# A change to a kernel

A Trainium2 kernel in raw Bass. Each change is traced through the code before it is run; then its result is given, and at the end why.

## The inputs

From the reference program:

~~~python
D_MODEL = 1024
BATCH = 1
SEQ = 512
DEPTH = 2
N_MIXERS = 2
N_HEADS = 8
QK_NOPE_DIM = 128
QK_ROPE_DIM = 64
V_HEAD_DIM = 128
Q_LORA_RANK = 512
KV_LORA_RANK = 256
ROPE_THETA = 10000.0
Q_BLOCK = 128
POOL_WINDOWS = (2, 4, 8, 16)
N_POOL_GROUPS = len(POOL_WINDOWS)
POOL_GROUP_DIM = D_MODEL // N_POOL_GROUPS
D_FF_DENSE = 2688
N_EXPERTS = 8
TOP_K = 2
D_FF_EXPERT = 1344
MOE_BLOCK = 256
RMS_EPS = 1e-6
N_MLA_LAYERS = (DEPTH + 1) // 2
N_POOL_LAYERS = DEPTH // 2
kernel_name = "hybrid_mla_pool_moe_decoder"
_drawn_inputs = setup_inputs
def setup_inputs(seed: int = 0) -> dict:
    key = jax.random.key(seed)
    ks = iter(jax.random.split(key, 32))
    def w(shape, fan_in):
        return jax.random.normal(next(ks), shape, jnp.float32) * (fan_in ** -0.5)
    def gain(shape):
        return 1.0 + 0.05 * jax.random.normal(next(ks), shape, jnp.float32)
    LA, LB = N_MLA_LAYERS, N_POOL_LAYERS
    x = jax.random.normal(next(ks), (BATCH, SEQ, D_MODEL), jnp.float32)
    positions = (jnp.arange(SEQ, dtype=jnp.int32)[None, :]
                 + jax.random.randint(next(ks), (BATCH, 1), 0, 1024, dtype=jnp.int32))
    return {
        "x": x,
        "positions": positions,
        "attn_norm": gain((DEPTH, D_MODEL)),
        "ffn_norm": gain((DEPTH, D_MODEL)),
        "mla_w_down": w((LA, D_MODEL, Q_LORA_RANK + KV_LORA_RANK + QK_ROPE_DIM), D_MODEL),
        "mla_q_norm": gain((LA, Q_LORA_RANK)),
        "mla_w_uq": w((LA, Q_LORA_RANK, N_HEADS * (QK_NOPE_DIM + QK_ROPE_DIM)), Q_LORA_RANK),
        "mla_kv_norm": gain((LA, KV_LORA_RANK)),
        "mla_w_ukv": w((LA, KV_LORA_RANK, N_HEADS * (QK_NOPE_DIM + V_HEAD_DIM)), KV_LORA_RANK),
        "mla_w_o": w((LA, N_HEADS * V_HEAD_DIM, D_MODEL), N_HEADS * V_HEAD_DIM),
        "pool_w": w((LB, N_POOL_GROUPS, POOL_GROUP_DIM, POOL_GROUP_DIM), POOL_GROUP_DIM),
        "pool_scale": gain((LB, D_MODEL)),
        "ffn_w_gate": w((LA, D_MODEL, D_FF_DENSE), D_MODEL),
        "ffn_w_up": w((LA, D_MODEL, D_FF_DENSE), D_MODEL),
        "ffn_w_down": w((LA, D_FF_DENSE, D_MODEL), D_FF_DENSE),
        "moe_router": w((LB, D_MODEL, N_EXPERTS), D_MODEL),
        "moe_w_gate": w((LB, N_EXPERTS, D_MODEL, D_FF_EXPERT), D_MODEL),
        "moe_w_up": w((LB, N_EXPERTS, D_MODEL, D_FF_EXPERT), D_MODEL),
        "moe_w_down": w((LB, N_EXPERTS, D_FF_EXPERT, D_MODEL), D_FF_EXPERT),
        "final_norm": gain((D_MODEL,)),
    }
def setup_inputs(seed=0):
    import zlib
    import numpy as np
    out = dict(_drawn_inputs(seed))
    spreads = {}
    factors = {'mla_q_norm': 2.741}
    for name, (base, spread) in spreads.items():
        noise = np.random.default_rng([zlib.crc32(name.encode()), seed]).standard_normal(out[name].shape)
        drawn = base * np.exp(spread * noise) if base else spread * noise
        out[name] = __import__('jax').numpy.asarray(drawn.astype(out[name].dtype))
    for name, factor in factors.items():
        out[name] = (out[name] * factor).astype(out[name].dtype)
    return out
~~~

## The kernel

This version passes the check below. Parts that the changes do not touch are left out, as marked.

~~~python
from contextlib import ExitStack
import concourse.bass as bass
import numpy as np
from concourse import mybir
F32 = mybir.dt.float32
F32R = mybir.dt.float32r
BF16 = mybir.dt.bfloat16
I32 = mybir.dt.int32
ACT = mybir.ActivationFunctionType
ALU = mybir.AluOpType
AX = mybir.AxisListType
P = 128
D = 1024
S = 512
T = S // P
# ... lines 16 to 19 left out
VD = 128
# ... lines 21 to 41 left out
JMAX = E + 2 * S // (C + 1) + 1
# ... lines 43 to 71 left out
class plan_weights:
    def __init__(self):
        self.at = {}
        flat = []
        def add(name, slots, stages, twice=()):
            for j, (slot, stage) in enumerate(zip(slots, stages)):
# ... lines 78 to 87 left out
        last, uses, seen = {}, [0] * STAGES, {}
        for n, (place, slot, stage, dmas) in enumerate(flat):
# ... lines 90 to 113 left out
def trunk(nc, a, out):
    plan = plan_weights()
    with ExitStack() as ctx:
# ... lines 117 to 121 left out
        def over(name, shape, host, at=0, dt=F32R):
            return nc.alloc_sbuf_tensor_at(name, shape, dt, offset=base[host] + 4 * at)
        def sem(name):
            return ctx.enter_context(nc.semaphore(name))
        bank = [ctx.enter_context(nc.psum_tensor(f"bank{b}", [P, 512], F32)) for b in range(8)]
# ... lines 127 to 129 left out
        big_hi = sb("big_hi", [P, 8 * S], F32R)
        big_lo = sb("big_lo", [P, 8 * S], F32R)
        act_hi_mem = sb("act_hi_mem", [P, 6 * S], F32R)
        act_lo_mem = sb("act_lo_mem", [P, 6 * S], F32R)
        h = sb("h", [P, T, D])
        scratch = sb("scratch", [P, 9216])
# ... lines 136 to 144 left out
        krT = sb("krT", [P, S])
        qr_now = sb("qr_now", [P, S])
# ... lines 147 to 152 left out
        row_sum = sb("row_sum", [P, 8])
        row_inv = sb("row_inv", [P, 8])
        picked = sb("picked", [P, T, E], BF16)
        gate0 = sb("gate0", [P, T])
        gate1 = sb("gate1", [P, T])
        dest = sb("dest", [P, 2 * T], I32)
        table = sb("table", [1, 32], I32)
        from_y = sb("from_y", [P, 2 * T], I32)
        gate_y = sb("gate_y", [P, 2 * T])
        slot_vals = sb("slot_vals", [P, T, 4])
        slot_info = sb("slot_info", [P, 2])
        slot_at = sb("slot_at", [P, 2], I32)
        posi = sb("posi", [P, T], I32)
        iota_e = sb("iota_e", [P, E])
        iota_j = sb("iota_j", [1, NJ])
        qn_hi, qn_lo, kn_hi, kn_lo = (over(name, [P, 2, S], "h", 2 * S * n)
# ... lines 169 to 174 stand in the diff
            ("big_lo", 2 * UNIT * n) for n in range(2)]
        hi_home = [("w_hi", 2 * UNIT * n) for n in range(4)] + [("big_hi", 2 * UNIT * n) for n in range(2)]
        u_raw = [over(f"u_raw{n}", [P, 2 * UNIT], host, at, F32) for n, (host, at) in enumerate(raw_home)]
        u_lo = [over(f"u_lo{n}", [P, 2 * UNIT], host, at) for n, (host, at) in enumerate(raw_home)]
        u_hi = [over(f"u_hi{n}", [P, 2 * UNIT], host, at) for n, (host, at) in enumerate(hi_home)]
        nx_hi = over("nx_hi", [P, KD, P], "act_hi_mem")
        nx_lo = over("nx_lo", [P, KD, P], "act_lo_mem")
        na_hi = [over(f"na_hi{n}", [P, 4, P], "act_hi_mem", 1024 + 512 * n) for n in range(2)]
        na_lo = [over(f"na_lo{n}", [P, 4, P], "act_lo_mem", 1024 + 512 * n) for n in range(2)]
        na_full = [over(f"na_full{n}", [P, 4, P], "act_hi_mem", 1024 + 512 * n, F32) for n in range(2)]
        na_silu = over("na_silu", [P, 512], "act_hi_mem", 2048, F32)
        na_nat = over("na_nat", [P, 512], "act_hi_mem", 2560, F32)
        n_y = over("n_y", [P, D], "act_lo_mem", 2048, F32)
        stage_first = (n_y, over("stage_hi", [P, D], "act_hi_mem", 2048, F32))
        slot_of = over("slot_of", [P, T, P], "act_hi_mem", 2048, F32)
        late = over("late", [P, 16 * T], "act_lo_mem", 2048, F32)
        gain_last = over("gain_last", [P, D], "krT", 0, F32)
        hnT_hi, hnT_lo = (m[:, :].rearrange("p (k s) -> p k s", k=8) for m in (big_hi, big_lo))
        oT_hi, oT_lo, zT_hi, zT_lo = hnT_hi, hnT_lo, hnT_hi, hnT_lo
        cqT_hi, cqT_lo = (m[:, 0:4 * S].rearrange("p (k s) -> p k s", k=4) for m in (act_hi_mem, act_lo_mem))
        ckvT_hi, ckvT_lo = (m[:, 4 * S:6 * S].rearrange("p (k s) -> p k s", k=2) for m in (act_hi_mem, act_lo_mem))
        f_hi, f_lo = (m[:, 0:FG * S].rearrange("p (k s) -> p k s", k=FG) for m in (act_hi_mem, act_lo_mem))
        def view(at, n, k=None):
            v = scratch[:, at:at + n]
            return v if k is None else v.rearrange("p (k n) -> p k n", k=k)
        xn = view(0, T * D, T)
        zero_rows = scratch[:, 0:D]
        cn = view(5120, 1792, 2)
        krope_tmp = view(6912, 128, 2)
        gain_c = view(7040, QR + KVR)
        freq = view(5120, ROPE // 2)
        posf = view(5152, T)
# ... lines 207 to 218 stand in the diff
        pscale = view(6144, 1024)
        logitsT = qr_now[0:E, :]
        iota_c = cos_t[:, :, :].rearrange("p t n -> p (t n)")[:, 0:C]
        chosen_x = view(4096, T * C, T)
        route = view(6144, 1024)
        band_first = view(7168, 4 * (P + WMAX), 4)
        rows_banks = ((6, 7), (4, 5))
        x_groups = ((1, 0, 3), (7, 3, 6), (3, 6, 8))
        yn = scratch[0:CH, 2048:4096].rearrange("p (k n) -> p k n", k=2)
        xg = scratch[0:CH, 4096:6144].rearrange("p (k n) -> p k n", k=2)
        yT = view(6144, KD * C, KD)
        xT = view(6144 + KD * C, KD * C, KD)
        e_silu = krT[:, 0:2 * C].rearrange("p (k n) -> p k n", k=2)
        e_act = qr_now[:, 0:2 * C].rearrange("p (k n) -> p k n", k=2)
        e_up = e_silu[:, 1, :]
        y_in = view(0, 6 * D, 6)
        slot_h, slot_a = (view((6 + n) * D, D) for n in range(2))
        slot_y = y_in[:, 2, :]
        n_x = view(4096, D)
# ... lines 238 to 262 left out
        hbuf = nc.dram_tensor("hbuf", (S, D), F32, kind="Internal").ap()
# ... lines 264 to 300 left out
        c_std = sem("c_std")
        c_ready = sem("c_ready")
        cT_done = sem("cT_done")
        cT_hi = sem("cT_hi")
        cT_lo = sem("cT_lo")
        down_freed = sem("down_freed")
        rope_done = sem("rope_done")
        rope_turned = sem("rope_turned")
        rope_hi = sem("rope_hi")
        rope_ready = sem("rope_ready")
        q2_done = sem("q2_done")
        q2_ready = sem("q2_ready")
        q_done = sem("q_done")
        k_done = sem("k_done")
        v_done = sem("v_done")
        q_hi = sem("q_hi")
        q_lo = sem("q_lo")
# ... lines 318 to 323 stand in the diff
        inv_ready = sem("inv_ready")
        probs_ready = sem("probs_ready")
        pT_done = sem("pT_done")
        pT_act = sem("pT_act")
        pT_dve = sem("pT_dve")
        pv_done = sem("pv_done")
        o_hi = sem("o_hi")
        o_lo = sem("o_lo")
        wo_done = sem("wo_done")
        wo_freed = sem("wo_freed")
        h_attn = sem("h_attn")
        gu_done = sem("gu_done")
        silu_ready = sem("silu_ready")
        prod_ready = sem("prod_ready")
        act_hi = sem("act_hi")
        act_lo = sem("act_lo")
        ffn_done = sem("ffn_done")
# ... lines 341 to 404 left out
        def _(sp):
# ... lines 406 to 440 left out
            with sp.Fori(0, FI) as i:
                for j in range(FG):
                    for q, w in enumerate((f_gate, f_up)):
# ... lines 444 to 449 left out
            def wide_unit(u, e):
                raw, sem_ = u_raw[u % RAWS], w_landed(u)
                for p, pair in enumerate(W_GU):
                    if u in pair:
                        k = 4 * pair.index(u)
                        for q, m in enumerate((m_gate, m_up)):
# ... lines 456 to 458 left out
                if u == W_EDGE:
                    for q, m in enumerate((m_gate, m_up)):
# ... lines 461 to 472 left out
            for u in range(3):
                wide_unit(u, slice(0, 1))
            sp.wait_ge(ffn_done, 8 * FI)
            for u in (3, 4):
                wide_unit(u, slice(0, 1))
# ... lines 478 to 483 left out
            for u in range(5, RAWS):
                wide_unit(u, slice(0, 1))
# ... lines 486 to 501 left out
            def unit(u, e, n):
# ... lines 503 to 508 left out
                for f in range(3):
                    w = NCOL[f]
                    if GU_AT[f] <= at < GU_END[f]:
                        k = 2 * (at - GU_AT[f])
                        for q, m in enumerate((m_gate, m_up)):
# ... lines 514 to 545 left out
        def _(pool):
# ... lines 547 to 566 left out
            g.iota(slot_vals[:, :, :], [[P, T], [0, 4]], base=-S, channel_multiplier=1, allow_small_or_imprecise_dtypes=True
# ... lines 568 to 570 left out
            for n, w in enumerate(WINDOWS):
# ... lines 572 to 576 left out
            for n, w in enumerate(WINDOWS):
# ... lines 578 to 586 left out
            for n, w in enumerate(WINDOWS):
# ... lines 588 to 592 left out
                link(g.tensor_tensor(band[:, n, 0:P], band[:, n, 0:P], ident[:, :], ALU.subtract))
                link(g.tensor_tensor(band0[:, n, :], band0[:, n, :], ident[:, 0:WMAX], ALU.subtract))
            pool.sem_inc(consts_ready, 1)
            pool.wait_ge(pv_done, H)
            pool.wait_ge(pT_dve, H)
# ... lines 598 to 658 left out
            def slot_rows(n):
                dst, src, rows = ((slot_h, hbuf, S), (slot_a, ybuf, JMAX * C))[n]
# ... lines 661 to 691 left out
            pool.indirect_dma_start(out=out[0], out_offset=bass.IndirectOffsetOnAxis(ap=slot_at[:, 0:1], axis=0),
                                    in_=slot_a, in_offset=None, bounds_check=S - 1, oob_is_err=False).then_inc(slot_stored, 16)
        @block.scalar
        def _(act):
# ... lines 696 to 701 left out
            def split(name, j, i=0, job=0, n=UNIT, parts=P):
                st, sl = plan.stage(name, j), plan.slot(name, j, i)
                act.wait_ge(landed[st], plan.landed(name, j, i, job))
                s.copy(w_hi[0:parts, sl, 0:n], stage(st)[0:parts, 0:n]).then_inc(weight_hi, 1)
# ... lines 706 to 708 left out
            def norm_hi(q, t, banks=(0, 1)):
                act.wait_ge(xnT_done, q + 1)
                for b in range(2):
                    last = s.copy(hnT_hi[:, 4 * b:4 * b + 4, t * P:(t + 1) * P],
# ... lines 713 to 734 left out
            def c_hi(t):
                act.wait_ge(cT_done, t + 1)
                tok = slice(t * P, (t + 1) * P)
                s.copy(cqT_hi[:, :, tok], bank[2][:, :].rearrange("p (k n) -> p k n", k=4))
                s.copy(kr_hi[:, tok], bank[3][:, 2 * P:3 * P])
                s.copy(ckvT_hi[:, :, tok], bank[3][:, 0:2 * P].rearrange("p (k n) -> p k n", k=2)).then_inc(cT_hi, 1)
            x_std(0)
            for b, (signal, count, done) in enumerate(((first_rows, 2, first_rows), (xnT_done, 1, xnT_hi))):
                act.wait_ge(signal, count)
                s.copy(hnT_hi[:, 4 * b:4 * b + 4, 0:P], bank[b][:, :].rearrange("p (k n) -> p k n", k=4)).then_inc(done, 1)
# ... lines 745 to 756 left out
            s.activation(sin_t[:, :, 0:32], trig_arg[:, 2], ACT.Sin).then_inc(trig_done, 1)
            c_std_of(0)
            norm_hi(2, 2)
            norm_hi(3, 3)
            c_hi(0)
            c_std_of(1)
            c_hi(1)
            c_std_of(2)
            for j, (name, n) in enumerate((("rope", 0), ("rope", 1), ("pair", 0))):
                act.wait_ge(down_freed, j + 1)
                split(name, n)
            def q_out(pair, hd):
                act.wait_ge(q_done, 2 * pair + (hd + 1))
                s.mul(qn_hi[:, hd, :], bank[4][:, :], SCALE).then_inc(q_hi, 1)
            def k_out(pair, hd):
                act.wait_ge(k_done, 2 * pair + (hd + 1))
                s.copy(kn_hi[:, hd, :], bank[5][:, :]).then_inc(k_hi, 1)
# ... lines 774 to 779 stand in the diff
            c_hi(2)
            c_std_of(3)
            split("pair", 1)
            rope_q_hi(0)
            c_hi(3)
            for t in range(1, T):
                rope_q_hi(t)
# ... lines 787 to 792 stand in the diff
            q_out(0, 1)
            k_out(0, 1)
            def attention(pair, more, between):
                def exps(hd):
                    for qb in range(T):
                        if pair == 0 and hd == 0 and qb == T - 2:
                            q2_out(0, 1)
                        n = (qb + 1) * P
                        at = qb * (qb + 1) // 2 * P
                        col = 4 * hd + qb
                        act.wait_ge(max_ready, pair * 8 + col + 1)
                        s.activation(probs[:, hd, at:at + n], bank[qb][:, 0:n], ACT.Exp, bias=neg_max[:, col:col + 1],
# ... lines 805 to 812 stand in the diff
                exps(0)
                between(0)
                if more:
                    q_out(pair + 1, 0)
                turned(0)
                if more:
                    k_out(pair + 1, 0)
# ... lines 820 to 825 stand in the diff
                turned(1)
                if more:
                    k_out(pair + 1, 1)
# ... lines 829 to 834 stand in the diff
                    if 1 <= place <= 2:
                        act.wait_ge(q_done, pair * 2 + 2)
                        act.wait_ge(k_done, pair * 2 + 2)
                        split("pair", place - 1, pair + 2)
                return between
            for pair in range(H // 2 - 2):
                attention(pair, True, next_pair(pair))
            attention(H // 2 - 2, True, lambda place: [split("wo", k) for k in ((0,), (1,), (2, 3), (4,))[place]])
            act.wait_ge(k_done, H)
            attention(H // 2 - 1, False, lambda place: [split("wo", k) for k in ((5,), (6, 7), (), ())[place]])
            def ffn_split(j):
                act.wait_ge(wo_freed, 5 + j)
                split("ffn", j)
            for t in range(T):
                if t == T - 1:
                    ffn_split(0)
                    norm_hi(T + 2, 2)
# ... lines 852 to 859 left out
            def ffn_act(i, j):
# ... lines 861 to 863 left out
                s.copy(f_hi[:, j, :], f_act[:, j % 2, :]).then_inc(act_hi, 1)
# ... lines 865 to 883 left out
            for d in range(KD):
                act.wait_ge(z_done, d + 1)
                s.copy(zT_hi[:, d, :], bank[d][:, :]).then_inc(z_hi, 1)
            def rows_T(t):
                act.wait_ge(xnT_done, 2 * T + t + 1)
                s.copy(xnT[t % 2][:, 0:4, :], bank[rows_banks[t % 2][0]][:, :].rearrange("p (k n) -> p k n", k=4)).then_inc(xnT_hi, 1)
# ... lines 890 to 900 left out
            for n, (b, k0, k1) in enumerate(x_groups):
                act.wait_ge(xT_done, n + 1)
                s.copy(xT[:, k0:k1, :], bank[b][:, 0:(k1 - k0) * C].rearrange("p (k n) -> p k n", n=C)).then_inc(xT_ready, 1)
# ... lines 904 to 906 left out
            def unit_hi(u, n):
# ... lines 908 to 910 left out
                s.copy(u_hi[u % HIS][0:rows, 0:size], u_raw[u % RAWS][0:rows, 0:size]).then_inc(n_hi, 1)
            def expert_job(job, final=False):
# ... lines 913 to 928 left out
                s.copy(e_up[0:FTAIL, :], bank[0][FTAIL:P, 0:C]).then_inc(silu_ready, 1)
                if final:
                    act.wait_ge(xT_done, job + 4)
                    for b, k0, k1 in ((1, 0, 3), (7, 3, 6), (3, 6, 8)):
                        last = s.copy(nx_hi[:, k0:k1, :],
# ... lines 934 to 936 left out
                for b, k0, k1 in ((4, 0, 3), (5, 3, 6), (6, 6, 8)):
# ... lines 938 to 941 left out
                    last = s.copy(yT[:, k0:k1, :], bank[b][:, 0:(k1 - k0) * C].rearrange("p (k n) -> p k n", n=C))
# ... lines 943 to 947 left out
                for b in range(2):
                    last = s.copy(yn[:, 0, b * 512:b * 512 + 512], bank[4 + b][0:CH, :])
# ... lines 950 to 962 left out
            def narrow_job(n, final=False):
# ... lines 964 to 968 left out
                def act_hi_out(f):
                    act.wait_ge(n_turned, n * 3 + (f + 1))
                    if f < 2:
                        s.copy(na_hi[f][:, :, :], bank[6][:, :].rearrange("p (c n) -> p c n", c=4)).then_inc(n_act_hi, 1)
                    else:
                        s.copy(na_hi[0][:, 0:2, :], bank[6][:, 0:2 * P].rearrange("p (c n) -> p c n", c=2))
                        s.copy(na_hi[0][0:FTAIL, 2, :], bank[6][0:FTAIL, 2 * P:3 * P]).then_inc(n_act_hi, 1)
                def act_out(f):
                    act.wait_ge(n_turned, n * 3 + (f + 1))
                    if f < 2:
                        s.copy(na_full[f][:, :, :], bank[6][:, :].rearrange("p (c n) -> p c n", c=4)).then_inc(n_act_hi, 1)
                    else:
                        s.copy(na_full[0][:, 0:2, :], bank[6][:, 0:2 * P].rearrange("p (c n) -> p c n", c=2))
                        s.copy(na_full[0][0:FTAIL, 2, :], bank[6][0:FTAIL, 2 * P:3 * P]).then_inc(n_act_hi, 1)
# ... lines 983 to 1013 left out
                for b in range(2):
                    last = s.copy(nx_hi[:, 4 * b:4 * b + 4, :], bank[2 + b][:, :].rearrange("p (k n) -> p k n", k=4))
# ... lines 1016 to 1021 left out
                s.copy(n_y[:, 0:512], bank[4][:, :]).then_inc(n_y_left, 1)
# ... lines 1023 to 1037 left out
        def _(pe):
            t_ = nc.tensor
            def mm3(dst, st_hi, st_lo, mv_hi, mv_lo, start, stop, check=False):
                t_.matmul(dst, st_lo, mv_hi, start=start, stop=False, skip_group_check=check)
                t_.matmul(dst, st_hi, mv_lo, start=False, stop=False, skip_group_check=check)
                return t_.matmul(dst, st_hi, mv_hi, start=False, stop=stop, skip_group_check=check)
# ... lines 1044 to 1046 left out
            def transposes(src, banks):
                for k in range(8):
                    last = t_.transpose(bank[banks[k // 4]][:, k % 4 * P:k % 4 * P + P], src[:, k * P:(k + 1) * P], ident[:, :])
# ... lines 1050 to 1056 left out
            def tok(t):
                return slice(t * P, (t + 1) * P)
# ... lines 1059 to 1077 left out
            def latents_T(t):
# ... lines 1079 to 1081 left out
                for k in range(7):
                    last = t_.transpose(bank[2 + k // 4][:, k % 4 * P:k % 4 * P + P], cn[:, t % 2, k * P:(k + 1) * P],
                                        ident[:, :])
                last.then_inc(cT_done, 1)
            def keep_clock(b, count):
                for _ in range(count):
                    t_.matmul(bank[b][:, 0:P], ident[:, :], ident[:, :], start=True, stop=True)
# ... lines 1089 to 1091 left out
            for b, (signal, done) in enumerate(((first_rows, first_rows), (xn_ready, xnT_done))):
                pe.wait_ge(signal, 1)
                for k in range(4 * b, 4 * b + 4):
                    last = t_.transpose(bank[b][:, k % 4 * P:k % 4 * P + P], xn[:, 0, k * P:(k + 1) * P], ident[:, :])
# ... lines 1096 to 1103 left out
            def rope_q(t):
# ... lines 1105 to 1107 left out
                for k in range(4):
                    sl = weights("rope", k // 2)
                    at = slice(k % 2 * 512, k % 2 * 512 + 512)
# ... lines 1111 to 1113 left out
            def q2_T(pair, hd):
                pe.wait_ge(q_lo, 2 * pair + hd + 1)
                for t in range(T):
                    both = rotated[t][:, pair * 2 + hd].rearrange("p two n -> p (two n)").bitcast(F32)
                    last = t_.transpose(bank[4][:, tok(t)], both, ident[:, :])
# ... lines 1119 to 1140 left out
            def values(pair, blocks):
                if pair and blocks[0] == 0:
                    pe.wait_ge(v_ready, 2 * pair)
# ... lines 1144 to 1149 left out
                if blocks[-1] == T - 1:
                    last.then_inc(v_done, 1)
# ... lines 1152 to 1162 left out
            pe.wait_ge(rope_ready, T)
# ... lines 1164 to 1166 left out
            def attention(pair, filler):
                def scores(hd):
                    pe.wait_ge(k_lo, pair * 2 + hd + 1)
                    pe.wait_ge(q2_ready, pair * 2 + hd + 1)
                    for qb in range(T):
                        if qb == T - 1:
                            pe.wait_ge(o_lo, pair * 2 + hd + 1)
                        dst, n = bank[qb], (qb + 1) * P
                        mm3(dst[:, 0:n], qn_hi[:, hd, tok(qb)], qn_lo[:, hd, tok(qb)], kn_hi[:, hd, 0:n], kn_lo[:, hd, 0:n],
                            True, False)
                        t_.matmul(dst[:, 0:n], q2[:, hd, tok(qb)], kr_lo[:, 0:n], start=False, stop=False)
                        t_.matmul(dst[:, 0:n], q2[:, hd, tok(qb)], kr_hi[:, 0:n], start=False, stop=True
                                  ).then_inc(scores_done, 1)
                def turn(hd):
                    for qb in range(T):
                        pe.wait_ge(probs_ready, pair * 8 + 4 * hd + qb + 1)
                        at = qb * (qb + 1) // 2 * P
                        for kb in range(qb + 1):
                            col = (qb - kb) * P + (256 if kb == 3 else 0)
                            last = t_.transpose(bank[min(kb, 2)][:, col:col + P],
# ... lines 1187 to 1198 stand in the diff
                    filler(2 * hd)
                    turn(hd)
                    filler(2 * hd + 1)
                    head_out(hd)
            def next_pair(pair):
                def filler(place):
                    if place == 0:
                        if pair == 0:
                            q2_T(0, 1)
                        values(pair + 1, (0, 1))
                        q_head(pair + 1, 0)
                    elif place == 1:
                        k_head(pair + 1, 0)
                        q2_T(pair + 1, 0)
                    elif place == 2:
                        values(pair + 1, (2, 3))
# ... lines 1215 to 1221 left out
            def wo_part(t, k):
                sl = weights("wo", k)
                for half in range(2):
                    at = slice(512 * half, 512 * half + 512)
# ... lines 1226 to 1231 left out
            def first_heads(place):
                if place == 2:
                    pe.wait_ge(v_ready, H)
# ... lines 1235 to 1258 left out
            def first_tiles():
                for half in range(2):
                    at = slice(256 * half, 256 * half + 256)
# ... lines 1262 to 1273 left out
            def ffn(i, first=False):
# ... lines 1275 to 1286 left out
                def down_tile(t, j, half):
                    at = slice(512 * half, 512 * half + 512)
# ... lines 1289 to 1307 left out
            for t, d in [(t, d) for half in range(2) for t in range(2) for d in range(4 * half, 4 * half + 4)] + [
# ... lines 1309 to 1315 left out
                last = t_.matmul(bank[d][:, t * P:t * P + n], xn[:, t, d * P:(d + 1) * P], bands,
# ... lines 1317 to 1337 left out
            def logits(t):
                pe.wait_ge(xnT_hi, 2 * T + t + 1)
                pe.wait_ge(xnT_lo, 2 * T + t + 1)
                for k in range(KD):
                    last = t_.matmul(bank[2 + t // (T - 1)][0:E, tok(t)], router[:, k, :], xnT[t % 2][:, k, :],
# ... lines 1343 to 1363 left out
            for t in range(T):
                last = t_.transpose(bank[2][:, t * E:(t + 1) * E], logitsT[:, tok(t)], ident[0:E, 0:E])
# ... lines 1366 to 1368 left out
            for t in range(T):
                for c in range(t + 1):
                    last = t_.matmul(bank[5][:, t * E:(t + 1) * E], (before_b if c == t else ones_b)[:, :], picked[:, c, :],
                                     start=c == 0, stop=c == t)
            for c in range(T):
                last = t_.matmul(bank[5][:, T * E:(T + 1) * E], ones_b[:, :], picked[:, c, :], start=c == 0, stop=c == T - 1)
# ... lines 1375 to 1377 left out
            def first_x():
                for k in range(KD):
                    b, k0 = x_banks[k // 3]
                    at = (k - k0) * C
                    for t in range(T):
                        if k == 0:
                            pe.wait_ge(sel_ready, t + 1)
                        last = t_.matmul(bank[b][:, at:at + C], xn[:, t, k * P:(k + 1) * P], chosen_x[:, t, :],
# ... lines 1386 to 1388 left out
            def x_T(at):
                pe.wait_ge(xg_landed, at * 16 - 16)
                for k in range(KD):
                    b, k0 = x_banks[k // 3]
                    for q in range(2):
                        col = (k - k0) * C + q * CH
                        last = t_.transpose(bank[b][:, col:col + CH], xg[:, q, k * P:(k + 1) * P], ident[0:CH, 0:CH])
                last.then_inc(xT_done, 1)
            def columns(dst, f, q, job, first=False):
                for k in range(KD):
# ... lines 1399 to 1404 left out
                    last = t_.matmul(dst[:, 0:C], u_raw[u % RAWS][:, at:at + P], xT[:, k, :], start=k == 0, stop=k == KD - 1)
# ... lines 1406 to 1409 left out
            def edge(job):
                pe.wait_ge(w_landed(W_EDGE), w_landings(W_EDGE, job))
                for k in range(KD):
                    last = t_.matmul(bank[0][:, 0:C], u_raw[W_EDGE % RAWS][:, k * P:(k + 1) * P], xT[:, k, :],
                                     start=k == 0, stop=k == KD - 1)
                last.then_inc(expert_used, 1)
            def down_tile(f, job, by_bank=False):
# ... lines 1417 to 1421 left out
                for k in range(KD):
                    col = k % 3 * C
                    at = (f - W_DOWN.index(u)) * D + k * P
                    last = t_.matmul(bank[4 + k // 3][:, col:col + C], u_raw[u % RAWS][0:parts, at:at + P], e_act[0:parts, f % 2, :],
# ... lines 1426 to 1436 left out
            def expert_job(job, final=False):
# ... lines 1438 to 1452 left out
                else:
                    pe.wait_ge(slots_ready, 1)
                    for t in range(T):
                        last = t_.matmul(bank[2][:, 0:4], slot_of[:, t, :], slot_vals[:, t, :], start=t == 0, stop=t == T - 1)
# ... lines 1457 to 1459 left out
                for q in range(2):
                    for k in range(KD):
                        last = t_.transpose(bank[4 + 2 * q + k // 4][0:CH, k % 4 * P:k % 4 * P + P], yT[:, k, q * CH:(q + 1) * CH],
# ... lines 1463 to 1470 left out
            def narrow_job(n, final=False):
# ... lines 1472 to 1481 left out
                def turn(f):
# ... lines 1483 to 1489 left out
                    for c in range(4 if f < 2 else 2):
                        last = t_.transpose(bank[6][:, c * P:(c + 1) * P], na_nat[:, c * P:(c + 1) * P], ident[:, :])
                    if f == 2:
                        last = t_.transpose(bank[6][0:FTAIL, 2 * P:3 * P], na_nat[:, 2 * P:2 * P + FTAIL], ident[:, :])
                    last.then_inc(n_turned, 1)
                def down_pair(f, j):
# ... lines 1496 to 1503 left out
                    for c in range(1 if tail else 2):
                        hi, lo = (m[f % 2][0:rows, 2 * j + c, :] for m in (na_hi, na_lo))
                        for half in range(2):
                            at = slice(c * D + 512 * half, c * D + 512 * half + 512)
                            if plain:
                                last = t_.matmul(bank[4 + half][:, :], na_full[f % 2][0:rows, 2 * j + c, :],
# ... lines 1510 to 1514 left out
                def last_halves():
                    for half in range(2):
                        for c, (u, rows) in enumerate(((NU - 2, P), (NU - 2, P), (NU - 1, FTAIL))):
                            if half == 0 and c != 1:
                                pe.wait_ge(n_landed[u % RAWS], n_landings(u, n))
                            at = slice(c % 2 * D + 512 * half, c % 2 * D + 512 * half + 512)
                            last = t_.matmul(bank[4 + half][:, :], na_full[0][0:rows, c, :], u_raw[u % RAWS][0:rows, at],
                                             start=False, stop=c == 2)
                        last.then_inc(slot_half, 1)
                def x_turn():
                    pe.wait_ge(n_x_landed, n * 16 + 16)
                    pe.wait_ge(n_prod, n * 3 + 3)
                    for k in range(KD):
                        last = t_.transpose(bank[2 + k // 4][:, k % 4 * P:k % 4 * P + P], n_x[:, k * P:(k + 1) * P], ident[:, :])
# ... lines 1529 to 1561 left out
        def _(dve):
# ... lines 1563 to 1568 left out
            def split(name, j, i=0, job=0, n=UNIT, parts=P):
                st, sl = plan.stage(name, j), plan.slot(name, j, i)
                dve.wait_ge(weight_hi, plan.unit(name, j, i, job) + 1)
                v.tensor_tensor(w_lo[0:parts, sl, 0:n], stage(st)[0:parts, 0:n], w_hi[0:parts, sl, 0:n],
                                ALU.subtract).then_inc(weight_lo, 1)
# ... lines 1574 to 1583 left out
            def norm_lo(q, t, banks=(0, 1)):
                dve.wait_ge(xnT_hi, q + 1)
                for b in range(2):
                    at = (slice(None), slice(4 * b, 4 * b + 4), slice(t * P, (t + 1) * P))
                    last = v.tensor_tensor(hnT_lo[at], bank[banks[b]][:, :].rearrange("p (k n) -> p k n", k=4), hnT_hi[at],
                                           ALU.subtract)
# ... lines 1590 to 1601 left out
            def latents(t):
# ... lines 1603 to 1611 left out
                link(rotate(kr.unsqueeze(1).unsqueeze(1), krope_tmp[:, 0, :].unsqueeze(1).unsqueeze(1),
                            bank[b + 1][:, KVR:KVR + ROPE].unsqueeze(1).unsqueeze(1), 1, slice(t, t + 1)))
                v.tensor_copy(c[:, DOWN:DOWN + ROPE], kr).then_inc(c_ready, 1)
            def latents_lo(t):
                dve.wait_ge(cT_hi, t + 1)
                tok = slice(t * P, (t + 1) * P)
                v.tensor_tensor(cqT_lo[:, :, tok], bank[2][:, :].rearrange("p (k n) -> p k n", k=4), cqT_hi[:, :, tok],
                                ALU.subtract)
                v.tensor_tensor(kr_lo[:, tok], bank[3][:, 2 * P:3 * P], kr_hi[:, tok], ALU.subtract)
                v.tensor_tensor(ckvT_lo[:, :, tok], bank[3][:, 0:2 * P].rearrange("p (k n) -> p k n", k=2),
                                ckvT_hi[:, :, tok], ALU.subtract).then_inc(cT_lo, 1)
# ... lines 1623 to 1625 left out
            for half, signal in enumerate((first_rows, xn_ready)):
                at = slice(512 * half, 512 * half + 512)
                v.scalar_tensor_tensor(xn[:, 0, at], h[:, 0, at], rms[:, 0:1], gain[:, at], ALU.mult, ALU.mult
                                       ).then_inc(signal, 1)
            for b, (signal, count) in enumerate(((first_rows, 3), (xnT_hi, 1))):
                dve.wait_ge(signal, count)
                at = (slice(None), slice(4 * b, 4 * b + 4), slice(0, P))
                last = v.tensor_tensor(hnT_lo[at], bank[b][:, :].rearrange("p (k n) -> p k n", k=4), hnT_hi[at], ALU.subtract)
# ... lines 1634 to 1646 left out
            link(v.tensor_scalar(turns, turns, ROUND, None, ALU.subtract))
            for part in TWO_PI:
                link(v.scalar_tensor_tensor(angle, turns, -part, angle, ALU.mult, ALU.add))
            link(v.tensor_scalar(over, angle, np.pi / 2, 2 * np.pi, ALU.is_gt, ALU.mult))
            link(v.scalar_tensor_tensor(folded, angle, np.pi / 2, over, ALU.add, ALU.subtract))
            v.tensor_scalar(trig_arg[:, 0], angle, PI_IN, -PI_IN, ALU.min, ALU.max)
            v.tensor_scalar(trig_arg[:, 1], folded, PI_IN, -PI_IN, ALU.min, ALU.max)
            link(v.tensor_scalar(over, angle, -1.0, None, ALU.mult))
            v.tensor_scalar(trig_arg[:, 2], over, PI_IN, -PI_IN, ALU.min, ALU.max).then_inc(trig_ready, 1)
# ... lines 1656 to 1670 left out
            def rotate_q(t):
                dve.wait_ge(rope_done, t + 1)
                if t >= 2:
                    dve.wait_ge(rope_ready, t - 1)
                shape = "p (t h n) -> p t h n"
                q, out_, tmp = (m.rearrange(shape, t=1, h=H) for m in (bank[rope_bank[t]][:, :], turned[t % 2], rope_tmp))
                rotate(out_, tmp, q, H, slice(t, t + 1)).then_inc(rope_turned, 1)
            def rotate_lo(t):
                dve.wait_ge(rope_hi, t + 1)
                v.scalar_tensor_tensor(rotated[t][:, :, 1, :], turned[t % 2].rearrange("p (h n) -> p h n", h=H), SCALE,
                                       rotated[t][:, :, 0, :], ALU.mult, ALU.subtract).then_inc(rope_ready, 1)
            def q_out(pair, hd):
                dve.wait_ge(q_hi, 2 * pair + (hd + 1))
                v.scalar_tensor_tensor(qn_lo[:, hd, :], bank[4][:, :], SCALE, qn_hi[:, hd, :], ALU.mult, ALU.subtract
                                       ).then_inc(q_lo, 1)
            def k_out(pair, hd):
# ... lines 1687 to 1696 stand in the diff
            split("pair", 1)
            rotate_q(1)
            latents_lo(3)
            rotate_lo(0)
            rotate_q(2)
            rotate_lo(1)
            rotate_q(3)
            rotate_lo(2)
            q_out(0, 0)
            rotate_lo(3)
            k_out(0, 0)
            dve.wait_ge(v_done, 1)
            dve.wait_ge(rope_ready, T)
            v_out(0)
            v_out(1)
            for j in range(2):
# ... lines 1713 to 1716 left out
            def attention(pair, more, between):
                def softmax(hd):
                    def largest(qb):
                        col = 4 * hd + qb
                        dve.wait_ge(scores_done, pair * 8 + col + 1)
                        own = bank[qb][:, qb * P:(qb + 1) * P]
                        link(v.tensor_tensor(own, own, causal[:, :], ALU.add))
                        v.tensor_reduce(neg_max[:, col:col + 1], bank[qb][:, 0:(qb + 1) * P], AX.X, ALU.max, negate=True
                                        ).then_inc(max_ready, 1)
                    def divide(qb):
                        col = 4 * hd + qb
                        at, n = qb * (qb + 1) // 2 * P, (qb + 1) * P
                        dve.wait_ge(exp_ready, pair * 8 + col + 1)
                        v.reciprocal(row_inv[:, col:col + 1], row_sum[:, col:col + 1]).then_inc(inv_ready, 1)
                        dve.wait_ge(inv_ready, pair * 8 + col + 1)
                        v.tensor_scalar(probs[:, hd, at:at + n], probs[:, hd, at:at + n], row_inv[:, col:col + 1], None,
                                        ALU.mult).then_inc(probs_ready, 1)
                    largest(0)
                    largest(1)
                    for qb in range(T):
                        divide(qb)
# ... lines 1738 to 1745 stand in the diff
                    v.tensor_tensor(oT_lo[:, at, :], bank[3][:, :].unsqueeze(1), oT_hi[:, at, :],
                                    ALU.subtract).then_inc(o_lo, 1)
                softmax(0)
                between(0)
                if more:
                    q_out(pair + 1, 0)
                turned(0)
                if more:
                    k_out(pair + 1, 0)
                head_out(0)
                softmax(1)
                if more:
                    dve.wait_ge(v_done, pair + 2)
                    v_out(0)
                between(1)
                if more:
                    q_out(pair + 1, 1)
                turned(1)
                if more:
# ... lines 1765 to 1767 left out
                if more:
                    v_out(1)
# ... lines 1770 to 1776 left out
            def add_attention(t):
# ... lines 1778 to 1782 left out
                for half in range(2):
                    at = slice(512 * half, 512 * half + 512)
# ... lines 1785 to 1798 left out
            def ffn_act(i, j):
# ... lines 1800 to 1804 left out
                v.tensor_tensor(f_lo[:, j, :], f_act[:, j % 2, :], f_hi[:, j, :], ALU.subtract).then_inc(act_lo, 1)
# ... lines 1806 to 1812 left out
            def ffn(i, following, scaling=None, final=False):
# ... lines 1814 to 1820 left out
                for half in range(2):
                    following(half)
                    at = slice(512 * half, 512 * half + 512)
# ... lines 1824 to 1832 left out
            for d in range(KD):
                dve.wait_ge(z_hi, d + 1)
                v.tensor_tensor(zT_lo[:, d, :], bank[d][:, :], zT_hi[:, d, :], ALU.subtract).then_inc(z_lo, 1)
# ... lines 1836 to 1838 left out
            def add_mix(t):
                dve.wait_ge(mix_done, t + 1)
                for half in range(2):
                    at = slice(512 * half, 512 * half + 512)
# ... lines 1843 to 1856 left out
            for n, part in enumerate((slice(0, S - P), slice(S - P, S))):
# ... lines 1858 to 1886 left out
            for n, onehot in enumerate((first, second)):
# ... lines 1888 to 1890 left out
            v.tensor_tensor(gate1[:, :], ordered[:, :, 1], ordered[:, :, 0], ALU.subtract).then_inc(chosen, 1)
            rank = bank[5][:, 0:T * E].rearrange("p (t e) -> p t e", t=T)
            link(v.tensor_tensor(slot0, first[:, :, 0], second[:, :, 0], ALU.add))
            link(v.tensor_scalar(slot0, slot0, -2.0 * S, 2.0 * S, ALU.mult, ALU.add))
# ... lines 1895 to 1904 left out
            for more in range(2, -(-S // C)):
                link(v.scalar_tensor_tensor(start_of, count, float(more * C), start_of, ALU.is_gt, ALU.add))
# ... lines 1907 to 1909 left out
            link(v.tensor_tensor(runs[:, E:], start_of, runs[:, 0:E], ALU.subtract))
# ... lines 1911 to 1914 left out
            link(v.tensor_tensor(starts, ends, runs, ALU.subtract))
            link(v.tensor_tensor(start_of, starts[:, 0:E], starts[:, E:], ALU.subtract))
# ... lines 1917 to 1920 left out
            for n, onehot in enumerate((first, second)):
# ... lines 1922 to 1932 left out
            v.scalar_tensor_tensor(row[:, NJ + 2:NJ + 3], row[:, 0:1], -1.0, ends[0:1, E - 1:E], ALU.add, ALU.subtract)
# ... lines 1934 to 1938 left out
            any_last, slot, other, own = (field(8 + n) for n in range(4))
# ... lines 1940 to 1945 left out
            link(v.tensor_scalar(rel, place_f, base_of, None, ALU.subtract))
# ... lines 1947 to 1965 left out
            link(v.tensor_tensor(moved, near[:, T:2 * T], near[:, 0:T], ALU.subtract))
# ... lines 1967 to 1969 left out
            link(v.tensor_tensor(own, first_in, gate1[:, :], ALU.mult))
            v.tensor_tensor(slot_vals[:, :, 2], own, gate_y[:, 0:T], ALU.add)
# ... lines 1972 to 1981 left out
            def unit_lo(u, n):
                rows, size = n_size(u)
                dve.wait_ge(n_hi, n * NU + (u + 1))
                v.tensor_tensor(u_lo[u % RAWS][0:rows, 0:size], u_raw[u % RAWS][0:rows, 0:size], u_hi[u % HIS][0:rows, 0:size],
                                ALU.subtract).then_inc(n_lo, 1)
            def expert_job(job, final=False):
# ... lines 1988 to 1999 left out
                if final:
                    dve.wait_ge(n_x_hi, 1)
                    for b, k0, k1 in ((1, 0, 3), (7, 3, 6), (3, 6, 8)):
                        last = v.tensor_tensor(nx_lo[:, k0:k1, :],
                                               bank[b][:, 0:(k1 - k0) * C].rearrange("p (k n) -> p k n", n=C)[:, :, 0:P],
                                               nx_hi[:, k0:k1, :], ALU.subtract)
# ... lines 2006 to 2014 left out
                if final:
                    dve.wait_ge(slots_done, 1)
                    v.tensor_scalar(slot_at[:, 0:1], bank[2][:, 0:1], float(S), None, ALU.add)
# ... lines 2018 to 2041 left out
            def narrow_job(n, final=False):
# ... lines 2043 to 2048 left out
                def act_lo_out(f):
                    dve.wait_ge(n_act_hi, n * 3 + (f + 1))
                    if f < 2:
                        v.tensor_tensor(na_lo[f][:, :, :], bank[6][:, :].rearrange("p (c n) -> p c n", c=4), na_hi[f][:, :, :],
                                        ALU.subtract).then_inc(n_act_lo, 1)
                    else:
                        v.tensor_tensor(na_lo[0][:, 0:2, :], bank[6][:, 0:2 * P].rearrange("p (c n) -> p c n", c=2),
                                        na_hi[0][:, 0:2, :], ALU.subtract)
                        v.tensor_tensor(na_lo[0][0:FTAIL, 2, :], bank[6][0:FTAIL, 2 * P:3 * P], na_hi[0][0:FTAIL, 2, :],
                                        ALU.subtract).then_inc(n_act_lo, 1)
# ... lines 2059 to 2082 left out
                for b in range(2):
                    last = v.tensor_tensor(nx_lo[:, 4 * b:4 * b + 4, :], bank[2 + b][:, :].rearrange("p (k n) -> p k n", k=4),
                                           nx_hi[:, 4 * b:4 * b + 4, :], ALU.subtract)
# ... lines 2086 to 2107 left out
            def slot_row_sum(half):
                at = slice(512 * half, 512 * half + 512)
# ... lines 2110 to 2112 left out
            def slot_row_gain(half):
                at = slice(512 * half, 512 * half + 512)
# ... lines 2115 to 2129 left out
def kernel(**inputs):
# ... lines 2131 to 2137 left out
    out = nc.dram_tensor("out_0", (1, S, D), F32, kind="ExternalOutput").ap()
# ... lines 2139 to 2141 left out
~~~

## The check

Each version is built for the chip and then run in the instruction-level simulator with its race detector on. The run must end, and the outputs must be finite and agree with the reference within bounds. A version can fail by a data race, a semaphore race, a deadlock, NaN or inf, wrong values, a read of memory that it has not written, or a refusal by the build. The simulator fills memory that was never written with NaN and refuses most reads of bytes that still belong to an earlier tile.

## Change 1, to the kernel above

~~~diff
--- before.py
+++ after.py
@@ -169,6 +169,10 @@
                                       for n, name in enumerate(("qn_hi", "qn_lo", "kn_hi", "kn_lo")))
         q2 = over("q2", [P, 2, S], "big_hi", 6 * S)
         rotated = [over(f"rotated{t}", [P, H, 2, ROPE], "scratch", at) for t, at in enumerate((0, 1024, 3072, 4096))]
+        v_hi = over("v_hi", [P, T, 2 * VD], "scratch", 2048)
+        v_lo = over("v_lo", [P, 2, T, VD], "big_lo", 6 * S)
+        probsT_hi = over("probsT_hi", [P, 1280], "scratch", 7680)
+        probsT_lo = [over(f"probsT_lo{n}", [P, 1280], "scratch", 5120 + 1280 * n) for n in range(2)]
         kr_hi = over("kr_hi", [P, S], "krT")
         kr_lo = over("kr_lo", [P, S], "qr_now")
         raw_home = [("stage_own", 2 * UNIT * n) for n in range(3)] + [("w_lo", 2 * UNIT * n) for n in (1, 2, 0, 3)] + [
@@ -207,12 +211,10 @@
         angle, turns, folded, over = (view(5184 + P * n, P, T) for n in range(4))
         trig_arg = view(7808, 384).rearrange("p (a t n) -> p a t n", a=3, t=T)
         gain = view(8192, D)
-        v_nat = view(2048, 1024, T)
         rope_bank = (0, 1, 4, 0)
         turned = [view(2048 + 512 * n, 512) for n in range(2)]
         rope_tmp = view(8192, 512)
         probs = view(5120, 2560, 2)
-        probsT = view(7680, 1280)
         f_silu = view(4096, 1024, 2)
         f_act = view(5120, 1024, 2)
         xnT = [view(4096 + 1024 * n, 1024, 8) for n in range(2)]
@@ -318,6 +320,7 @@
         k_hi = sem("k_hi")
         k_lo = sem("k_lo")
         v_ready = sem("v_ready")
+        v_high = sem("v_high")
         scores_done = sem("scores_done")
         max_ready = sem("max_ready")
         exp_ready = sem("exp_ready")
@@ -774,6 +777,11 @@
             def q2_out(pair, hd):
                 act.wait_ge(q2_done, 2 * pair + (hd + 1))
                 s.copy(q2[:, hd, :], bank[4][:, :]).then_inc(q2_ready, 1)
+            def v_out(hd):
+                for b in range(2):
+                    last = s.copy(v_hi[:, 2 * b:2 * b + 2, hd * VD:(hd + 1) * VD],
+                                  bank[6 + b][:, :].rearrange("p (t h n) -> p t h n", t=2, h=2)[:, :, hd, :])
+                last.then_inc(v_high, 1)
             def rope_q_hi(t):
                 act.wait_ge(rope_turned, t + 1)
                 s.mul(rotated[t][:, :, 0, :], turned[t % 2].rearrange("p (h n) -> p h n", h=H), SCALE).then_inc(rope_hi, 1)
@@ -787,6 +795,10 @@
             q_out(0, 0)
             k_out(0, 0)
             q2_out(0, 0)
+            act.wait_ge(v_done, 1)
+            act.wait_ge(rope_ready, T)
+            v_out(0)
+            v_out(1)
             act.wait_ge(rope_done, T)
             for j in range(2):
                 split("pair", j, 1)
@@ -805,8 +817,8 @@
                                      accum_out=row_sum[:, col:col + 1]).then_inc(exp_ready, 1)
                 def turned(hd):
                     act.wait_ge(pT_done, pair * 2 + hd + 1)
-                    s.copy(probsT[:, 0:512], bank[0][:, :])
-                    s.copy(probsT[:, 896:1280], bank[2][:, 0:384]).then_inc(pT_act, 1)
+                    for b, (at, n) in enumerate(((0, 512), (512, 384), (896, 384))):
+                        s.copy(probsT_hi[:, at:at + n], bank[b][:, 0:n]).then_inc(pT_act, 1)
                 def head_out(hd):
                     act.wait_ge(pv_done, pair * 2 + hd + 1)
                     s.copy(oT_hi[:, bass.ds(pair * 2 + hd, 1), :], bank[3][:, :].unsqueeze(1)).then_inc(o_hi, 1)
@@ -820,6 +832,9 @@
                     q2_out(pair + 1, 0)
                 head_out(0)
                 exps(1)
+                if more:
+                    act.wait_ge(v_done, pair + 2)
+                    v_out(0)
                 between(1)
                 if more:
                     q_out(pair + 1, 1)
@@ -829,6 +844,8 @@
                     q2_out(pair + 1, 1)
                 between(2)
                 head_out(1)
+                if more:
+                    v_out(1)
                 between(3)
             def next_pair(pair):
                 def between(place):
@@ -1187,12 +1204,18 @@
                                                 probs[:, hd, at + kb * P:at + kb * P + P], ident[:, :])
                     last.then_inc(pT_done, 1)
                 def head_out(hd):
-                    pe.wait_ge(pT_act, pair * 2 + hd + 1)
+                    pe.wait_ge(pT_act, pair * 6 + (3 * hd + 3))
+                    pe.wait_ge(v_ready, pair * 2 + hd + 1)
+                    own = slice(hd * VD, (hd + 1) * VD)
+                    for kb, at in enumerate((0, 512, 896, 1152)):
+                        t_.matmul(bank[3][:, kb * P:S], v_lo[:, hd, kb, :], probsT_hi[:, at:at + S - kb * P],
+                                  start=kb == 0, stop=False)
+                        t_.matmul(bank[3][:, kb * P:S], v_hi[:, kb, own], probsT_hi[:, at:at + S - kb * P],
+                                  start=False, stop=False)
                     pe.wait_ge(pT_dve, pair * 2 + hd + 1)
-                    pe.wait_ge(v_ready, pair * 2 + hd + 1)
                     for kb, at in enumerate((0, 512, 896, 1152)):
-                        last = t_.matmul(bank[3][:, kb * P:S], v_nat[:, kb, hd * VD:(hd + 1) * VD],
-                                         probsT[:, at:at + S - kb * P], start=kb == 0, stop=kb == T - 1)
+                        last = t_.matmul(bank[3][:, kb * P:S], v_hi[:, kb, own], probsT_lo[hd][:, at:at + S - kb * P],
+                                         start=False, stop=kb == T - 1)
                     last.then_inc(pv_done, 1)
                 for hd in range(2):
                     scores(hd)
@@ -1687,10 +1710,14 @@
                 dve.wait_ge(k_hi, 2 * pair + (hd + 1))
                 v.tensor_tensor(kn_lo[:, hd, :], bank[5][:, :], kn_hi[:, hd, :], ALU.subtract).then_inc(k_lo, 1)
             def v_out(hd):
+                v_outs[0] += 1
+                dve.wait_ge(v_high, max(2, v_outs[0]))
                 for b in range(2):
-                    last = v.tensor_copy(v_nat[:, 2 * b:2 * b + 2, hd * VD:(hd + 1) * VD],
-                                         bank[6 + b][:, :].rearrange("p (t h n) -> p t h n", t=2, h=2)[:, :, hd, :])
+                    last = v.tensor_tensor(v_lo[:, hd, 2 * b:2 * b + 2, :],
+                                           bank[6 + b][:, :].rearrange("p (t h n) -> p t h n", t=2, h=2)[:, :, hd, :],
+                                           v_hi[:, 2 * b:2 * b + 2, hd * VD:(hd + 1) * VD], ALU.subtract)
                 last.then_inc(v_ready, 1)
+            v_outs = [0]
             rotate_q(0)
             latents_lo(2)
             latents(3)
@@ -1738,8 +1765,10 @@
                         if qb + 2 < T:
                             largest(qb + 2)
                 def turned(hd):
-                    dve.wait_ge(pT_done, pair * 2 + hd + 1)
-                    v.tensor_copy(probsT[:, 512:896], bank[1][:, 0:384]).then_inc(pT_dve, 1)
+                    for b, (at, n) in enumerate(((0, 512), (512, 384), (896, 384))):
+                        dve.wait_ge(pT_act, pair * 6 + (3 * hd + b + 1))
+                        last = v.tensor_tensor(probsT_lo[hd][:, at:at + n], bank[b][:, 0:n], probsT_hi[:, at:at + n], ALU.subtract)
+                    last.then_inc(pT_dve, 1)
                 def head_out(hd):
                     dve.wait_ge(o_hi, pair * 2 + hd + 1)
                     at = bass.ds(pair * 2 + hd, 1)
~~~

### Trace

1. The hunks, in order.
- Allocation: new `v_hi` (scratch 2048..3072), `v_lo` (big_lo 6S..8S, 3072..4096), `probsT_hi` (scratch 7680..8960), and `probsT_lo[0]`, `probsT_lo[1]` (scratch 5120..6400, 6400..7680).
- Views: `v_nat` and `probsT` removed.
- Semaphore `v_high` added.
- ScalarE: new `v_out(hd)`, which copies banks 6 and 7 to `v_hi`. It is called twice before the pairs, then once after `exps(1)` and once after `head_out(1)` when `more`. `turned` now makes three copies, each raising `pT_act`.
- TensorE: `head_out` makes twelve products into bank 3 in place of four.
- VectorE: `v_out` subtracts into `v_lo`; `turned` subtracts banks 0..2 into `probsT_lo[hd]`.

2. Names. `over` is later rebound by `angle, turns, folded, over = (view(...)...)`. Is the new call made after that? The four new calls stand beside `rotated`, before the rebinding, so the function is still meant. `v_outs = [0]` stands after the definition of `v_out` but before the first call. The hosts "scratch" and "big_lo" are already used by `rotated` and `raw_home`.

3. Layout of the transposed probabilities. `col = (qb - kb) * P + (256 if kb == 3 else 0)` puts kb 0 in bank 0 columns 0..512, kb 1 in bank 1 columns 0..384, kb 2 in bank 2 columns 0..256, and kb 3 in bank 2 columns 256..384. The copies land at 0, 512 and 896, so kb 3 starts at 896 + 256 = 1152. The products read at (0, 512, 896, 1152) with widths 512, 384, 256 and 128. All 1280 columns are written before they are read.

4. Does `probsT_lo[hd]` destroy probabilities still needed? It lies exactly on `probs[:, hd]`, which is 1280 wide. VectorE writes it after `pT_act`, which ScalarE raises after `pT_done`, which follows the last transpose of that head. The next writer of `probs[:, 0]` is `exps(0)` of the following pair on ScalarE. Before that, ScalarE's `head_out(0)` has waited `pv_done` at 2p+1, raised by the last product that reads `probsT_lo[0]`. For head 1 the wait is `pv_done` at 2p+2. Both reuses are ordered.

5. Reuse of `probsT_hi`. ScalarE's `turned(1)` waits `pT_done` 2p+2. The TensorE queue places `turn(1)` after `head_out(0)`, and the Trainium skill's TensorE page says matmuls complete in program order, so the product reads are over. VectorE's reads of it for head 0 are covered because `head_out(0)` waited `pT_dve` 2p+1. For the first write, `rope_tmp` (8192..8704) is VectorE's; `probs_ready`, and then `pT_done`, come after it.

6. Counts on `pT_act`. Each head gives 3 and each pair 6. Pair 0 head 0: VectorE waits 1, 2, 3 and TensorE waits 3. Pair 1 head 1: VectorE waits 10, 11, 12 and TensorE 6+6 = 12. Pair 3 head 1: the last is 24. `pT_dve` still rises once per head, so `pool.wait_ge(pT_dve, H)` is met at 8.

7. Bank conflicts in `turned`. VectorE reads bank b after ScalarE's copy of bank b has completed, while ScalarE is on bank b+1. TensorE may meanwhile start bank 3, after `pT_act` reaches 3 for the head. Has everyone left the scores in bank 3? ScalarE's exponentials precede its `turned`, and VectorE's reading in `largest(3)` precedes the final `probs_ready` awaited in `turn`. Banks 0..2 are written again by `scores(1)`, after `pT_dve`.

8. The `v_hi` start-up. `turned` views of the rope occupy 2048..3072, under `v_hi`. ScalarE waits `rope_ready` at T, after the last `rotate_lo` read, and its own rope reads come earlier. `v_done` 1 gives the data. VectorE's first `v_out` waits `max(2, 1)` = 2, so both ScalarE reads of banks 6 and 7 are finished; the second call also waits 2.

9. Can ScalarE's new wait for `v_done` 1 deadlock? It stands after `q2_out(0, 0)`. The TensorE lines that order the first `values` are left out. VectorE already stood at `v_done` 1 before its later pair splits and before the second head's low parts, so no requirement on those can precede `v_done`. What ScalarE now delays, `split("pair", j, 1)` and `q_out(0, 1)`, feeds those same later VectorE steps. No printed line forms a cycle.

10. Steady state. `v_high` totals 2 + 3·2 = 8, and VectorE waits 2, 2, 3, 4, 5, 6, 7, 8. In pair p, ScalarE's `v_out(0)` awaits `v_done` p+2, raised at filler place 2, after `scores(1)` and before `turn(1)`. Those scores need `q2_ready`, `k_lo` and `o_lo`, all produced earlier on the other queues, and `exps(1)` has already been served. No cycle appears.

11. Overwriting values still in use. ScalarE writes the head 0 half of `v_hi` after `pv_done` 2p+1, and the head 1 half after 2p+2. VectorE writes `v_lo[:, 0]` after `o_hi` of head 0. Could ScalarE's `v_out(1)` meet VectorE's `v_out(0)` in banks 6 and 7? ScalarE waited `pv_done` 2p+2, which needs `pT_dve` 2p+2, and VectorE raises that in `turned(1)`, later in its FIFO than `v_out(0)`. The next `values` to write bank 6 does so only after `v_ready` 2(p+2), which follows both reads.

12. `v_lo` against `oT_lo`. Head 0's half is 512 columns at 6S, which is `oT_lo[:, 6]`; head 1's is `oT_lo[:, 7]`. In pair 3, `oT_lo[:, 6]` is written after `o_hi`, hence after `pv_done` for head 6, when `v_lo[:, 0]` is spent. Head 7 goes the same way. The old `hnT_lo` readers are TensorE products earlier than `v_done`. Whether an unseen staging buffer uses these columns is in lines left out.

13. Product legality. Both operands are F32R, like those of `mm3`; each subtraction has one PSUM input. The first product has `start` true and covers all 512 columns, so its later partial-width products accumulate; no other matmul intervenes before `stop`. Splitting leaves out only low times low, so accuracy should hold.

14. Weighing. No fault was found. The riskiest access is `probsT_lo[hd]` written over `probs`; it is closed by `dve.wait_ge(pT_act, pair * 6 + (3 * hd + b + 1))` and, on reuse, by ScalarE's `pv_done` wait. What remains is unseen users of big_lo and of scratch after attention. The forecast is a pass.

Verdict before the run: it passes the check (chance of passing: 84 in 100).

### Result

The version passed the check.

## Why change 1 passed

A near version failed with a data race:

~~~text
PsumBankConflict: PSUM bank conflict (core 0): DVE READ(bank6) and the earlier Activation READ(bank6) both use PSUM bank 6, partitions 0-31, and nothing orders them: the earlier instruction is Activation instruction #73 and engine DVE is only synchronized with Activation instructions through #72.
Prior Instruction I-1477 : ACT TensorCopy out=[dt.float32r@v_hi_58_set+128:[[1024, 128], [256, 2], [1, 128]]] in=[dt.float32@bank6_set+128:[[512, 128], [256, 2], [1, 128]]] 
[cut]
~~~

From that version to this one:

~~~diff
--- before.py
+++ after.py
@@ -1712,5 +1712,5 @@
             def v_out(hd):
                 v_outs[0] += 1
-                dve.wait_ge(v_high, v_outs[0])
+                dve.wait_ge(v_high, max(2, v_outs[0]))
                 for b in range(2):
                     last = v.tensor_tensor(v_lo[:, hd, 2 * b:2 * b + 2, :],
~~~

The easiest place to break is the start-up. ScalarE runs `v_out(0)` and `v_out(1)` back to back, each copying from banks 6 and 7, while VectorE's first `v_out(0)` subtracts from those same banks. With `dve.wait_ge(v_high, v_outs[0])` the first wait is for 1, which only ScalarE's `v_out(0)` supplies, so ScalarE's `v_out(1)` may still be reading.

The near version's message shows this. The earlier access is the ScalarE copy to `v_hi_58_set+128` from `bank6_set+128`, which is head 1's half of bank 6. VectorE is ordered only through #72, likely the last copy of `v_out(0)`, while #73 is unordered. The printed line prevents it: `max(2, v_outs[0])` makes the first wait 2, so both calls have finished.

The deciding rule comes from the Trainium skill's PSUM page: two engines on one bank and quadrant conflict even when both read, and at different columns. The message reports such a conflict between two reads; that VectorE's read is of head 0's columns follows from the code, since its second call already waits for 2.

The second call waits 2 in either version, and the six after it wait 3 to 8 and need no such floor. Between the two ScalarE calls of a pair stands `act.wait_ge(pv_done, pair * 2 + hd + 1)`, which needs `pT_dve` from VectorE's `turned(1)`, later in VectorE's queue than its `v_out(0)`.

The trace in hindsight. Step 8 decided it: "VectorE's first `v_out` waits `max(2, 1)` = 2", so both ScalarE reads are over; the near version fails at exactly that place. Step 11 closed the later pairs correctly. Step 14 ranked `probsT_lo` over `probs` as riskiest; the near run shows a likelier break in the wait of step 8.

Step 9 rested on left-out lines: the order of the first `values` and the VectorE steps after its `v_out` calls. Step 12 likewise left unseen users of `big_lo` open. The pass settles both for the simulator: no cycle and no reported overlap. It also settles step 13's accuracy within the check's bounds. Behaviour on the chip was not run.

To carry over. When a second engine starts reading a PSUM bank that another engine reads in consecutive calls, check that the wait covers every call that can still be on that bank, not just the one producing the needed data; disjoint columns and read-only access do not help.
